# A change to a kernel

A Trainium2 kernel in Tile. Each change is traced through the code before it is run; then its result is given, and at the end why.

## The inputs

From the reference program:

~~~python
D_MODEL = 1024
BATCH = 1
SEQ = 128
DEPTH = 2
DEC_BATCH = 1
DEC_SEQ = 256
PAST_LEN = 128
GRID_W = 64
ATT_HEADS = 8
ATT_KV_HEADS = 2
ATT_GROUP = ATT_HEADS // ATT_KV_HEADS
HEAD_DIM = 64
WINDOW = 128
ATT_BLOCK = 128
ROPE_BASE = 10000.0
GLA_HEADS = 4
GLA_DK = 64
GLA_DV = 128
GLA_RANK = 16
GLA_TAU = 16.0
GLA_CHUNK = 64
POOL_GROUPS = 4
POOL_GROUP_DIM = 128
POOL_WINDOWS = (2, 4, 8, 16)
D_FF = -(-8 * D_MODEL // (3 * 256)) * 256
ATT_Q = ATT_HEADS * HEAD_DIM
ATT_KV = ATT_KV_HEADS * HEAD_DIM
GLA_QK = GLA_HEADS * GLA_DK
GLA_VW = GLA_HEADS * GLA_DV
POOL_W = POOL_GROUPS * POOL_GROUP_DIM
IN_SPLITS = (ATT_Q, ATT_KV, ATT_KV, GLA_QK, GLA_QK, GLA_VW, GLA_VW, GLA_RANK, GLA_RANK, POOL_W, D_MODEL, D_MODEL, D_MODEL)
IN_WIDTH = sum(IN_SPLITS)
EPS = 1e-6
NEG = -1e30
kernel_name = 'hybrid_dit_prefix_ctx_step'
_drawn_inputs = setup_inputs
def setup_inputs(seed: int = 0) -> dict:
    key = jax.random.key(seed)
    ks = jax.random.split(key, 32)
    f32 = jnp.float32
    nrm = lambda k, shape, s: jax.random.normal(k, shape, f32) * s
    gain = lambda k, shape: 1.0 + 0.02 * jax.random.normal(k, shape, f32)
    D = D_MODEL
    return {
        'x_prompt': nrm(ks[0], (BATCH, SEQ, D), 1.0),
        'x_sample': nrm(ks[1], (DEC_BATCH, DEC_SEQ, D), 1.0),
        'c': nrm(ks[2], (DEC_BATCH, D), 1.0),
        'cache_k': nrm(ks[3], (DEC_BATCH, DEPTH, PAST_LEN, ATT_KV_HEADS, HEAD_DIM), 1.0),
        'cache_v': nrm(ks[4], (DEC_BATCH, DEPTH, PAST_LEN, ATT_KV_HEADS, HEAD_DIM), 1.0),
        'state_gla': nrm(ks[5], (DEC_BATCH, DEPTH, 2, GLA_HEADS, GLA_DK, GLA_DV), 1.0),
        'c_ctx': nrm(ks[6], (D,), 1.0),
        'w_in': nrm(ks[7], (DEPTH, D, IN_WIDTH), D ** -0.5),
        'g_qn': gain(ks[8], (DEPTH, HEAD_DIM)),
        'g_kn': gain(ks[9], (DEPTH, HEAD_DIM)),
        'att_sink': nrm(ks[10], (DEPTH, ATT_HEADS), 0.5),
        'w_gate2': nrm(ks[11], (DEPTH, 2, GLA_RANK, GLA_QK), GLA_RANK ** -0.5),
        'b_gate2': nrm(ks[12], (DEPTH, 2, GLA_QK), 0.1),
        'g_gla_out': gain(ks[13], (DEPTH, GLA_DV)),
        'w_pool': nrm(ks[14], (DEPTH, POOL_GROUPS, POOL_GROUP_DIM, POOL_GROUP_DIM), POOL_GROUP_DIM ** -0.5),
        'pool_scale': 1.0 + 0.1 * jax.random.normal(ks[15], (DEPTH, POOL_W), f32),
        'w_br_a': nrm(ks[16], (DEPTH, ATT_Q, D), ATT_Q ** -0.5),
        'w_br_b': nrm(ks[17], (DEPTH, GLA_VW, D), GLA_VW ** -0.5),
        'w_br_c': nrm(ks[18], (DEPTH, POOL_W, D), POOL_W ** -0.5),
        'w_out': nrm(ks[19], (DEPTH, D, D), D ** -0.5),
        'g_norm1': gain(ks[20], (DEPTH, D)),
        'g_norm2': gain(ks[21], (DEPTH, D)),
        'w_mod': nrm(ks[22], (DEPTH, D, 6 * D), D ** -0.5),
        'b_mod': nrm(ks[23], (DEPTH, 6 * D), 0.02),
        'w_ff_gate': nrm(ks[24], (DEPTH, D, D_FF), D ** -0.5),
        'w_ff_up': nrm(ks[25], (DEPTH, D, D_FF), D ** -0.5),
        'w_ff_down': nrm(ks[26], (DEPTH, D_FF, D), D_FF ** -0.5),
    }
def setup_inputs(seed=0):
    import zlib
    import numpy as np
    out = dict(_drawn_inputs(seed))
    spreads = {}
    factors = {'state_gla': 4.734,
     'g_qn': 24.329,
     'att_sink': 64.0,
     'g_gla_out': 7.114,
     'g_norm1': 2.952,
     'g_norm2': 2.8}
    for name, (base, spread) in spreads.items():
        noise = np.random.default_rng([zlib.crc32(name.encode()), seed]).standard_normal(out[name].shape)
        drawn = base * np.exp(spread * noise) if base else spread * noise
        out[name] = __import__('jax').numpy.asarray(drawn.astype(out[name].dtype))
    for name, factor in factors.items():
        out[name] = (out[name] * factor).astype(out[name].dtype)
    return out
~~~

## The kernel

This version passes the check below. Parts that the changes do not touch are left out, as marked.

~~~python
from contextlib import ExitStack
import concourse.bass as bass
import concourse.tile as tile
from concourse import mybir
from concourse._compat import with_exitstack
F32 = mybir.dt.float32
F32R = mybir.dt.float32r
U8 = mybir.dt.uint8
AF = mybir.ActivationFunctionType
ALU = mybir.AluOpType
AX = mybir.AxisListType
D = 1024
KT = D // 128
TC = 128
T = 384
HW = 25 * 128
NF = 22
L = 2
EPS = 1e-6
GLA_DV = 128
LEVELS = (128, 64, 32, 16, 8, 4, 2)
SEG = ((0, 128), (128, 384))
C_KA, C_VA, C_QB, C_KB, C_VB, C_RB, C_GL, C_UC = 512, 640, 768, 1024, 1280, 1792, 2304, 2336
C_GA, C_GB, C_GC = 2848, 3872, 4896
V_BMOD, V_N1, V_N2, V_PS, V_GLA, V_QN, V_KN, V_BG, NV = 0, 48, 56, 64, 68, 69, 70, 71, 75
class Kern:
    def __init__(self, ctx, tc, a, o):
        self.tc, self.nc, self.a, self.o = tc, tc.nc, a, o
        pool = lambda n, b, **k: ctx.enter_context(tc.tile_pool(name=n, bufs=b, **k))
        self.sb = pool("sb", 1)
        self.ps = pool("ps", 1, space=bass.MemoryType.PSUM)
        self.units = []
        self.segs = []
        self.threads = []
        self.wt = {}
        self.raw = {}
        self.n_split = 0
        self.n_raw = 0
        self.n_held = 0
# ... lines 40 to 45 stand in the diff
        self.accq = []
        self.htmp = {}
        self.pool_sub = set()
        self.low = []
        self.pend = set()
        self.late = []
        self.mark = 0
        self.modT = {}
        self.modfin = {}
        self.vec = {}
        self.nctr = 0
        self.sa_i = 0
        self.held = []
    def nm(self, s):
        self.nctr += 1
        return f"{s}_{self.nctr}"
    def t(self, tag, shape, dt=F32, bufs=1):
        return self.sb.tile(shape, dt, tag=tag, name=self.nm(tag), bufs=bufs)
    def mid(self, i, shape, dt=F32):
        return self.t(f"m{i}", shape, dt)
    def ev(self):
        return self.t("ev", [128, T], bufs=4)
    def p(self, tag, shape=(128, 512), bufs=1):
        return self.ps.tile(list(shape), F32, tag=tag, name=self.nm(tag), bufs=bufs)
    def pd(self):
        return self.p("d", bufs=3)
    def psa(self, hold=False):
        while self.sa_i % 4 in self.held:
            self.sa_i += 1
        i = self.sa_i % 4
        self.sa_i += 1
        if hold:
            self.held.append(i)
        return self.p(f"s{i}")
    def psg(self):
        return self.psa(), self.psa()
    def unit(self, key, dma, split=1024, mid=None):
        self.units.append((key, dma, split, mid))
        self.ringpos.append(None if mid is not None else self.n_ring)
        self.n_ring += mid is None
        return len(self.units) - 1
    def seg(self, units, fn, ticks=1):
        self.segs.append((units, fn, ticks))
    def run_low(self):
        low, self.low = self.low, []
        for f in low:
            f()
        self.pend.clear()
    def room(self, r):
        m = self.units[r][3]
        if m is not None:
            return m not in self.mid_used or self.mid_used[m] in self.freed
        p = self.ringpos[r] - self.RAWB
        return p < 0 or self.ringpos.index(p) in self.freed
    def pump(self):
        nc = self.nc
        self.run_low()
        while True:
            moved = False
            r = self.n_raw
            if r < len(self.units) and self.room(r):
                m = self.units[r][3]
                if m is None:
                    w = self.t("raw", [128, 1024], bufs=self.RAWB)
                else:
                    w = self.t(m if isinstance(m, str) else f"m{m}", [128, 1024])
                    self.mid_used[m] = r
                self.raw[r] = w
                self.units[r][1](w)
                self.n_raw += 1
                moved = True
            s = self.n_split
            if s < min(self.n_raw, self.split_lim):
                n = self.units[s][2]
                if not n:
                    self.n_split += 1
                    moved = True
                elif self.n_held < (self.HB):
                    f = slice(0, n)
                    w = self.raw.pop(s)
# ... lines 126 to 140 left out
    def run(self):
        for units, fn, ticks in self.segs:
# ... lines 143 to 146 left out
            for u in units:
                if self.wt.pop(u, None):
                    self.n_held -= 1
                else:
                    self.raw.pop(u)
# ... lines 152 to 159 left out
    def tick(self, n=1):
        for _ in range(n):
# ... lines 162 to 173 left out
    def join(self, gen):
        self.flush()
        for _ in gen:
# ... lines 177 to 179 left out
    def mm3(self, ps, u, nk, xs, k0, first, last, col=0, width=128):
# ... lines 181 to 184 left out
        for w, xi in ((h, 0), (h, 1), (l, 0)):
            for k in range(nk):
                nc.tensor.matmul(ps, w[:, k * width + col:k * width + col + 128], xs[xi](k0 + k),
# ... lines 188 to 192 left out
    def mm_side(self, pss, us, xs, after=None, lag=1):
# ... lines 194 to 285 left out
    def plan_start(self, rows, row_fn):
# ... lines 287 to 318 left out
        def post(n):
            raw = st.pop(n)
# ... lines 321 to 334 left out
        for s in range(KT + 2):
            if s < KT:
                for v in range(2):
                    self.seg([um[s][v]], lambda u, s=s, v=v: mod(u, s, v), 0)
            self.seg([], lambda s=s: copy(s), 0)
            if s == 0:
                self.seg([], bcast, 0)
            if 1 <= s <= KT:
                self.seg([], lambda s=s: post(s - 1), 0)
            if s == 1:
                self.seg([], self.x_rest, 0)
            if s == 4:
                self.seg([], lambda: self.load_gl(0), 0)
            if s == 4:
                self.seg([], lambda: self.prep_vec(0, 1), 0)
            if s == 6:
                self.seg([], self.started_fn, 0)
            if s >= 2:
                self.seg([ur[s - 2]], lambda u, s=s: row_fn(u, s - 2))
    def setup(self):
# ... lines 355 to 357 left out
        self.dmask = t("dmask", [128, 32])
        nc.sync.dma_start(self.dmask, a["dmask"])
        self.amask = t("amask", [128, 2, 128])
        nc.sync.dma_start(self.amask, a["amask"])
        self.sink = t("sink", [128, L, 8])
        for l in range(L):
            nc.sync.dma_start(self.sink[:, l], a["att_sink"][l:l + 1].to_broadcast([128, 8]))
        for _ in range(8):
            yield
        self.masks = t("masks", [128, 5, 32], U8)
        nc.vector.tensor_copy(self.masks.rearrange("p a b -> p (a b)"), mf[:, 0:160])
        self.nsink = t("nsink", [128, L, 8])
        nc.vector.tensor_scalar(self.nsink, self.sink, -1.0, None, op0=ALU.mult)
    def more_vec(self, l):
        self.load_vec(l)
        for _ in range(8):
            yield
        for part in range(2):
            self.prep_vec(l, part)
    def prep_vec(self, l, part):
        nc = self.nc
        c0, c1 = ((0, V_N2), (V_N2, NV))[part]
        ps = self.psa()
        nc.tensor.transpose(ps[:, 0:c1 - c0], self.vraw[l, part], self.ident[0:c1 - c0, 0:c1 - c0])
        if part == 0:
            self.vec[l] = self.t(f"vec{l}", [128, NV])
        v = self.vec[l]
        nc.vector.tensor_copy(v[:, c0:c1], ps[:, 0:c1 - c0])
        if part:
            nc.vector.tensor_scalar(v[:, V_QN:V_QN + 1], v[:, V_QN:V_QN + 1], 0.125, None, op0=ALU.mult)
            nc.vector.tensor_scalar(v[:, V_GLA:V_GLA + 1], v[:, V_GLA:V_GLA + 1], 0.5, None, op0=ALU.mult)
    def load_vec(self, l):
        nc, a = self.nc, self.a
        rows = lambda x: x.rearrange("(k p) -> k p", p=128)
        v = self.vraw[l, 0] = self.t("pr", [V_N2, 128], bufs=4)
        nc.sync.dma_start(v[V_BMOD:V_BMOD + 48], rows(a["b_mod"][l]))
        nc.sync.dma_start(v[V_N1:V_N1 + 8], rows(a["g_norm1"][l]))
        v = self.vraw[l, 1] = self.t("pr", [NV - V_N2, 128], bufs=4)
        at = lambda i, n=1: v[i - V_N2:i - V_N2 + n]
        q = nc.gpsimd
        q.dma_start(at(V_N2, 8), rows(a["g_norm2"][l]))
        q.dma_start(at(V_PS, 4), rows(a["pool_scale"][l]))
        q.dma_start(at(V_GLA), a["g_gla_out"][l:l + 1])
        q.dma_start(at(V_BG, 4), a["b_gate2"][l].rearrange("d (h p) -> (d h) p", p=128))
        for i in range(2):
            q.dma_start(at(V_QN)[:, i * 64:i * 64 + 64], a["g_qn"][l:l + 1])
            q.dma_start(at(V_KN)[:, i * 64:i * 64 + 64], a["g_kn"][l:l + 1])
    def mod_vec(self, l, v):
        st = {}
        def step(kt, mid):
            def fn(u):
                nc = self.nc
                if kt == 0:
                    st["ps"] = self.p("m")[:, 0:256]
                for j in range(4):
                    nc.tensor.matmul(st["ps"][32 * j:32 * j + 32], self.sc[:, kt, :],
                                     self.raw[u][:, j * 256:j * 256 + 256],
                                     start=kt == 0, stop=kt == KT - 1, tile_position=(0, 32 * j))
                if kt == KT - 1:
                    self.modfin[l, v] = self.spawn(self.mod_fin(l, v, st["ps"]))
            return [self.mod_unit(l, v, kt, mid)], fn, 0
        return [lambda mid, kt=kt: step(kt, mid) for kt in range(KT)]
    def mod_unit(self, l, v, kt, mid=None):
        return self.unit(("mod", l, v, kt), lambda tl: self.nc.sync.dma_start(
            tl, self.a["w_mod"][l][kt * 128:kt * 128 + 128, v * D:v * D + D]), 0, mid)
    def mod_vec_acc(self, l, v):
        st = {}
        def step(kt):
            def fn(u):
                nc = self.nc
                if kt == 0:
                    st["acc"] = [self.t(n, [128, 1024]) for n in ("P", "A")]
                for c, acc in enumerate(st["acc"]):
                    s = self.sc[:, kt, c:c + 1]
                    if kt == 0:
                        nc.vector.tensor_scalar(acc, self.raw[u], s, None, op0=ALU.mult)
                    else:
                        nc.vector.scalar_tensor_tensor(out=acc, in0=self.raw[u], scalar=s, in1=acc,
                                                       op0=ALU.mult, op1=ALU.add)
                if kt == KT - 1:
# ... lines 438 to 445 stand in the diff
                    self.nc.tensor.matmul(ps[32 * j:32 * j + 32, 0:256], self.pick[:, 32 * c:32 * c + 32],
                                          acc[:, j * 256:j * 256 + 256], start=c == 0, stop=c == 1,
                                          tile_position=(0, 32 * j))
# ... lines 449 to 456 stand in the diff
        nc.scalar.activation(raw, ps[:, 0:256], AF.Copy)
        for _ in range(6):
            yield
        while l not in self.vec:
            yield
        pt = self.psa()
        for b in range(2):
            nc.tensor.transpose(pt[:, b * 128:b * 128 + 128], raw[:, b * 128:b * 128 + 128], self.ident)
        m = self.modT[l]
        p4 = pt[:, 0:256].rearrange("p (b j v) -> p j b v", b=2, j=4)
        dst = m[:, v * 8:v * 8 + 8, :].rearrange("p (j b) v -> p j b v", j=4)
        src = pt[:, 0:256].rearrange("p (b j v) -> p j b v", b=2, j=4)[:, :, :, 0:2]
        bm = self.vec[l][:, V_BMOD + v * 8:V_BMOD + v * 8 + 8].rearrange("p (j b) -> p j b", j=4)
        nc.vector.tensor_tensor(dst, p4[:, :, :, 0:2], bm.unsqueeze(3).to_broadcast([128, 4, 2, 2]), op=ALU.add)
        if v == 1:
            self.scale1(l, 8, V_N1)
        elif v == 4:
            self.scale1(l, 32, V_N2)
        elif v in (2, 5):
            nc.vector.tensor_scalar(m[:, v * 8:v * 8 + 8], m[:, v * 8:v * 8 + 8], 0.5, None, op0=ALU.mult)
    def scale1(self, l, f, vg):
        m = self.modT[l]
        self.nc.vector.scalar_tensor_tensor(
            out=m[:, f:f + 8], in0=m[:, f:f + 8], scalar=1.0,
            in1=self.vec[l][:, vg:vg + 8].unsqueeze(2).to_broadcast([128, 8, 2]),
            op0=ALU.add, op1=ALU.mult)
    def ssq_add(self, n):
        nc = self.nc
        if n == 0:
            self.ssq = self.t("ssq", [128, T])
            nc.scalar.activation(self.ssq, self.x[n], AF.Square)
            return
        sq = self.ev()
        nc.scalar.activation(sq, self.x[n], AF.Square)
        e = nc.gpsimd if n < KT - 1 else nc.vector
        e.tensor_tensor(self.ssq, self.ssq, sq, op=ALU.add)
    def rsqrt_n(self, y, ms, n, scale):
        for _ in self.rsqrt_g(y, ms, n, scale):
            pass
    def rsqrt_g(self, y, ms, n, scale, shape=lambda v: v):
        nc = self.nc
        r = self.t("rsmall", [128, 2, 48], bufs=1)
        v, t1 = r[:, 0, 0:n], r[:, 1, 0:n]
        nc.scalar.activation(shape(y), ms, AF.Sqrt, bias=self.cst[:, 0:1], scale=scale)
        yield
        nc.vector.tensor_scalar(shape(v), ms, scale, EPS, op0=ALU.mult, op1=ALU.add)
        nc.vector.reciprocal(y, y)
        nc.vector.tensor_tensor(t1, y, y, op=ALU.mult)
        nc.vector.tensor_tensor(t1, t1, v, op=ALU.mult)
        nc.vector.tensor_scalar(t1, t1, -0.5, 1.5, op0=ALU.mult, op1=ALU.add)
        nc.vector.tensor_tensor(y, y, t1, op=ALU.mult)
    def load_sqrt(self):
        self.nc.scalar.activation(self.t("rs4", [128, 3]), self.cst[:, 0:3], AF.Sqrt)
    def load_gl(self, l):
        self.glw = self.t("glw", [128, 8, 32])
        self.nc.gpsimd.dma_start(self.glw, self.a["w_in"][l][:, C_GL:C_GL + 32].rearrange("(k p) c -> p k c", p=128))
    def norm(self):
        nc = self.nc
        pm = self.psa()[:, 0:3]
        for c in range(3):
            nc.tensor.matmul(pm[:, c:c + 1], self.ssq[:, c * 128:c * 128 + 128], self.cst[:, 2:3])
        y = self.t("rs4", [128, 3])
        self.rsqrt_n(y, pm, 3, 1.0)
        one, dg = self.ones(), self.diag(y)
        yield
        ps = self.psa()[:, 0:T]
        nc.tensor.matmul(ps, one, dg)
        rs = self.t("ssq", [128, T])
        nc.scalar.activation(rs, ps, AF.Copy)
        yield rs
    def pre(self, l, n, fa, fb):
        nc, m = self.nc, self.modT[l]
        x, h, lo = self.x[n], self.hhw[n], self.hlw[n]
        for v, (c0, c1) in enumerate(SEG):
            nc.scalar.activation(h[:, c0:c1], x[:, c0:c1], AF.Copy, scale=m[:, fa + n, v:v + 1])
        nc.scalar.activation(h[:, T:T + 2], m[:, fb + n, :], AF.Copy)
        nc.gpsimd.tensor_tensor(lo[:, T:T + 2], m[:, fb + n, :], h[:, T:T + 2].bitcast(F32), op=ALU.subtract)
        def low():
            for v, (c0, c1) in enumerate(SEG):
                nc.vector.scalar_tensor_tensor(out=lo[:, c0:c1], in0=x[:, c0:c1], scalar=m[:, fa + n, v:v + 1],
# ... lines 537 to 583 left out
    def hn_c(self, l, n, fb):
        tmp = self.htmp.pop(n)
# ... lines 586 to 591 left out
    def hn_after(self, k, k0, l, fa, fb, rs, most=(1, 2)):
        if k < k0:
            return
        a = lambda n: n < KT and self.hn_a(l, n, fa, fb, rs)
        if k == k0:
# ... lines 597 to 599 left out
        for _ in range(KT if k == KT - 1 else most[k > k0]):
# ... lines 601 to 618 left out
        P = self.P = self.t("P", [128, 12, 129])
# ... lines 620 to 645 left out
    def gla(self, l, st):
        nc, P = self.nc, self.P
# ... lines 648 to 692 left out
        def products(li):
            B = LEVELS[li]
            E = lev.pop(li)
# ... lines 696 to 880 left out
    def attn(self, l, st):
# ... lines 882 to 969 left out
        def trans(u):
            blk, j, v = units[u]
            nk = 1 if blk == 0 else 3
            e = prob.pop(u)[0]
# ... lines 974 to 979 left out
        def pv(w):
            blk, j, _ = units[2 * w]
            vidx = (0,) if blk == 0 else (1, 2, 3)
            qs = slice(blk * 128, blk * 128 + 128)
            pT = pTs.pop(w)
# ... lines 985 to 1008 left out
    def pool_mix(self, l, st):
# ... lines 1010 to 1013 left out
        for g in range(4):
# ... lines 1015 to 1029 left out
            for _ in range(4):
# ... lines 1031 to 1039 left out
    def w_cols(self, w, c0, nk=KT, k0=0, width=128):
        src = w[k0 * 128:(k0 + nk) * 128, c0:c0 + width].rearrange("(k p) c -> p k c", p=128)
        return lambda tl: self.nc.sync.dma_start(
            tl[:, 0:nk * width].rearrange("p (k c) -> p k c", k=nk), src)
    def plan_layer(self, l):
# ... lines 1045 to 1069 left out
        def row_fn(u, k):
            if k == 0:
                st["z"] = [self.pd() for _ in range(3)] + [
# ... lines 1073 to 1129 left out
        else:
            for k in range(KT):
# ... lines 1132 to 1134 left out
                self.seg([u], lambda u, k=k: row_fn(u, k))
        def tile_seg(key, c0, evac, u=None):
# ... lines 1137 to 1140 left out
            self.seg([ucol(key, c0) if u is None else u], fn)
        self.seg([], begin2, 0)
# ... lines 1143 to 1173 left out
        for j in range(4):
# ... lines 1175 to 1190 left out
            self.seg([self.unit((l, "q", j), q_dma)], q_fn)
        vps = {}
        for s in range(4):
# ... lines 1194 to 1217 left out
            self.seg([self.unit((l, "vb", s), self.w_cols(w_in, C_VB, nk=2, k0=2 * s, width=512))], vb_fn)
# ... lines 1219 to 1242 left out
        def branch(name, wname, c_gate, before, xs, perm, finish, last=False):
            for n2 in range(4):
# ... lines 1245 to 1250 left out
                for i in range(2):
                    self.seg([ucol((name, "g", 2 * n2 + i), c_gate + (2 * n2 + i) * 128)],
# ... lines 1253 to 1274 left out
                self.seg([ub], b_fn)
# ... lines 1276 to 1330 left out
        self.seg([uo(0), uo(1)], out_first)
        for n in range(2, KT):
            def o_fn(u, n=n):
                ps = self.pd()
                self.mm3(ps[:, 0:T], u, KT, mix, 0, True, True)
                out_evac(n, ps[:, 0:T])
            self.seg([uo(n)], o_fn)
    def plan_ffn(self, l, final):
        nc, a = self.nc, self.a
        st = {"u": {}}
        ucol = lambda w, j: self.unit((l, w, j), self.w_cols(a[w][l], j * 128))
        def act_g(pg):
            tt = self.t("tt", [128, T], bufs=2)
            nc.scalar.activation(tt, pg, AF.Tanh, scale=0.5)
            self.late.append(lambda: nc.vector.scalar_tensor_tensor(
                out=tt, in0=tt, scalar=1.0, in1=pg, op0=ALU.add, op1=ALU.mult))
            return tt
        def act_u(j, tt, pu):
            if j % 4 == 0:
                g = j // 4
                if g < NF // 4:
                    st["u"][g] = (self.mid(2 * g, [128, 4, T], F32R), self.mid(2 * g + 1, [128, 4, T], F32R))
                else:
                    m = self.mid(2 * g, [128, 4, T], F32R)
                    st["u"][g] = (m[:, 0:2], m[:, 2:4])
            nc.vector.tensor_tensor(tt, tt, pu, op=ALU.mult)
            h, lo = st["u"][j // 4]
            self.split_out(h[:, j % 4, :], lo[:, j % 4, :], tt)
        def first(u, i):
            ps = st[i] = self.pd() if i else self.psa(hold=True)
            def after(k):
                if i == 0 and k == 4:
                    st["norm"] = self.norm()
                    next(st["norm"])
                if i == 1 and k == 2:
                    st["rs"] = next(st["norm"])
                    self.run_low()
                if i == 1:
                    self.hn_after(k, 3, l, 32, 24, st.get("rs"), (4, 1))
                if i == 1 and k == 3:
                    st["bb"] = self.t("rsmall", [128, 2, 2])
                    st["rest"] = self.post(st["t"][0], st[0], st["rs"], st["bb"][:, 0])
                    self.held.clear()
            if i == 1:
                st["t"] = self.t("kn", [128, T]), self.t("KA", [128, T])
            self.mm_side((ps[:, 0:T + 2],), (u,), self.xw, after, 0)
        def second(u0, u1):
            if not final:
                self.spawn(self.more_vec(l + 1))
            p = [self.pd()[:, 0:T] for _ in range(2)]
            def after(k):
                if k == 2:
                    st["rest1"] = self.post(st["t"][1], st[1], st["rs"], st["bb"][:, 1])
                if k == 4:
                    st["rest"]()
                    st["rest1"]()
                    self.load_tanh()
            self.mm_side(p, (u0, u1), self.xs, after)
            t1 = act_g(p[0])
            t0 = act_g(st["t"][0])
            def late():
                act_u(0, t0, st["t"][1])
                act_u(1, t1, p[1])
            self.late.append(late)
        for j in range(NF):
            ug, uu = ucol("w_ff_gate", j), ucol("w_ff_up", j)
            if j == 0:
                self.seg([ug], lambda u: first(u, 0))
                self.seg([uu], lambda u: first(u, 1))
            elif j == 1:
                self.seg([ug, uu], second)
            else:
                hold = {}
                def fg(u, hold=hold):
                    ps = self.pd()
                    self.mm3(ps[:, 0:T], u, KT, self.xs, 0, True, True)
                    hold[0] = act_g(ps[:, 0:T])
                def fu(u, j=j, hold=hold):
                    ps = self.pd()
                    self.mm3(ps[:, 0:T], u, KT, self.xs, 0, True, True)
                    act_u(j, hold[0], ps[:, 0:T])
                self.seg([ug], fg)
# ... lines 1413 to 1418 stand in the diff
            if not final and n == 6:
                self.seg([], lambda: self.load_gl(l + 1), 0)
            for k0, nk in ((0, 8), (8, 7), (15, 7)):
                u = self.unit((l, "fd", n, k0), self.w_cols(a["w_ff_down"][l], n * 128, nk=nk, k0=k0), nk * 128)
                def fn(u, n=n, k0=k0, nk=nk, hold=hold):
                    if k0 == 0:
                        self.flush()
                        hold[0] = self.pd()
                    ps = hold[0][:, 0:T]
                    self.mm3(ps, u, nk, us, k0, k0 == 0, k0 == 15)
                    if k0 == 15:
                        if n == 0:
                            self.join(self.modfin[l, 5])
                        self.residual(l, n, ps, 40)
                        if final:
                            g_ = self.spawn(self.out_tile(n))
                            if n == KT - 1:
                                self.join(g_)
                        else:
                            self.ssq_add(n)
                            st.setdefault("pre", []).append(n)
                            if n == 5:
                                self.load_sqrt()
                    if not final and n >= 4 and st["pre"]:
                        if not st.get("joined"):
                            st["joined"] = True
                            for v in range(2):
# ... lines 1446 to 1452 stand in the diff
            self.seg(*self.accq.pop(0)())
    def out_tile(self, n):
        nc = self.nc
        yield
        yield
        if n == 0:
            self.y = self.t("hh", [128, KT, 3, 128])
        y = self.y[:, n]
        ps = self.psa()
        for c in range(3):
            nc.tensor.transpose(ps[:, c * 128:c * 128 + 128], self.x[n][:, c * 128:c * 128 + 128], self.ident)
        nc.vector.tensor_copy(y.rearrange("p c d -> p (c d)"), ps[:, 0:T])
        cs = slice(n * 128, n * 128 + 128)
        nc.sync.dma_start(self.o["y_prompt"][0][:, cs], y[:, 0])
        nc.sync.dma_start(self.o["y_sample"][0].rearrange("(c p) d -> p c d", c=2)[:, :, cs], y[:, 1:3])
@with_exitstack
def tile_hybrid_dit_step(ctx: ExitStack, tc: tile.TileContext, a, o):
    k = Kern(ctx, tc, a, o)
# ... lines 1471 to 1481 stand in the diff
            assert not k.accq
        assert not k.fillq
        k.head()
        k.run()
_INS = ['x_prompt', 'x_sample', 'c', 'cache_k', 'cache_v', 'state_gla', 'c_ctx', 'w_in', 'g_qn', 'g_kn',
        'att_sink', 'w_gate2', 'b_gate2', 'g_gla_out', 'w_pool', 'pool_scale', 'w_br_a', 'w_br_b', 'w_br_c',
        'w_out', 'g_norm1', 'g_norm2', 'w_mod', 'b_mod', 'w_ff_gate', 'w_ff_up', 'w_ff_down']
_OUTS = [('y_prompt', (1, 128, 1024)), ('y_sample', (1, 256, 1024)), ('new_k', (1, 2, 128, 2, 64)),
         ('new_v', (1, 2, 128, 2, 64)), ('new_state_gla', (1, 2, 2, 4, 64, 128))]
def _constants():
    import numpy as np
    f = np.float32
    t = np.arange(256)
    inv = (f(10000.0) ** (-np.arange(16, dtype=f) / f(16))).astype(f)
    rope = np.zeros((128, 512), f)
    for p in range(128):
        d = p % 64
        pos = ((t // 64) if d < 32 else (t % 64)).astype(f)
        ang = (pos * inv[d % 16]).astype(f)
        rope[p, 0:256] = np.cos(ang)
        rope[p, 256:512] = np.sin(ang) * (f(-1) if d % 32 < 16 else f(1))
    lmask = np.zeros((128, 5, 32), f)
    s = np.arange(128)[:, None] % 32
    u = np.arange(32)[None, :]
    for i, B in enumerate((32, 16, 8, 4, 2)):
        lmask[:, i] = (s // B == u // B) & ((s % B < B // 2) != (u % B < B // 2))
    lmask = lmask.reshape(128, 160)
    dmask = (2.0 * (s == u)).astype(f)
    a = np.arange(128)[:, None]
    m = np.arange(128)[None, :]
    amask = np.zeros((128, 2, 128), f)
    amask[:, 0] = np.where(m <= a, 0.0, -1e30)
    amask[:, 1] = np.where(m >= a, 0.0, -1e30)
    invc = np.zeros((1, 4 * 384), f)
    for g in range(4):
        w = 2 << g
        for c0, n in ((0, 128), (128, 256)):
            tt = np.arange(n)
            cnt = np.clip(tt - w // 2 + w, 0, n) - np.clip(tt - w // 2, 0, n)
            invc[0, g * 384 + c0:g * 384 + c0 + n] = f(1.0) / cnt.astype(f)
    return {'ident': np.eye(128, dtype=f), 'rope': rope, 'lmask': lmask, 'dmask': dmask, 'amask': amask,
            'invc': invc}
def kernel(**inputs):
    import numpy as _np
    import concourse.bacc as _bacc
    import concourse.tile as _tile
    from concourse import mybir as _mybir
    from concourse.bass_utils import run_bass_kernel_spmd as _run
    nc = _bacc.Bacc("TRN2", target_bir_lowering=False, num_devices=1)
    arrays, a, o = {}, {}, {}
    src = {n: _np.ascontiguousarray(inputs[n]) for n in _INS}
    src.update(_constants())
    for name, v in src.items():
        arrays[f"in_{name}_dram"] = v
        a[name] = nc.dram_tensor(f"in_{name}_dram", v.shape, _mybir.dt.from_np(v.dtype), kind="ExternalInput").ap()
    for name, shape in _OUTS:
        o[name] = nc.dram_tensor(f"out_{name}_dram", shape, F32, kind="ExternalOutput").ap()
    with _tile.TileContext(nc) as tc:
        tile_hybrid_dit_step(tc, a, o)
    r = _run(nc, [arrays], core_ids=[0])
    return tuple(r.results[0][f"out_{name}_dram"] for name, _ in _OUTS)
~~~

## The check

Each version is built for the chip and then run in the instruction-level simulator with its race detector on. The run must end, and the outputs must be finite and agree with the reference within bounds. A version can fail by a data race, a semaphore race, a deadlock, NaN or inf, wrong values, a read of memory that it has not written, or a refusal by the build. The simulator fills memory that was never written with NaN and refuses most reads of bytes that still belong to an earlier tile. Tile gives a tile its slot at its first write; tiles of one tag take their slots in the order in which the code first writes them, while other ready work may be reordered; a deadlock over slots is found when the kernel is built.

## Change 1, to the kernel above

~~~diff
--- before.py
+++ after.py
@@ -40,6 +40,7 @@
         self.freed = set()
         self.ringpos = []
         self.n_ring = 0
+        self.n_fill = 0
         self.split_lim = 0
         self.mid_used = {}
         self.fillq = []
@@ -438,8 +439,7 @@
                     self.modfin[l, v] = self.spawn(fin())
             return [self.mod_unit(l, v, kt)], fn, 0
         def fin():
-            for _ in range(5):
-                yield
+            yield
             ps = self.psa()
             for c, acc in enumerate(st["acc"]):
                 for j in range(4):
@@ -449,8 +449,11 @@
             yield from self.mod_fin(l, v, ps)
         return [lambda kt=kt: step(kt) for kt in range(KT)]
     def filler(self):
-        if self.fillq:
-            self.seg(*self.fillq.pop(0)(None))
+        self.n_fill += 1
+        if self.n_fill % 2 == 0:
+            for f in self.fillq[:2]:
+                self.seg(*f(None))
+            del self.fillq[:2]
     def mod_fin(self, l, v, ps):
         nc = self.nc
         raw = self.t("modraw", [128, 256])
@@ -1413,6 +1416,8 @@
                 self.seg([uu], fu)
             if j > 1:
                 self.acc_step()
+                if not final and j % 5 == 0 and len(self.accq) % KT:
+                    self.acc_step()
         us = tuple((lambda k, z=z: st["u"][k // 4][z][:, k % 4, :]) for z in range(2))
         for n in range(KT):
             hold = {}
@@ -1446,7 +1451,7 @@
                                 self.join(self.modfin[l + 1, v])
                         self.pre(l + 1, st["pre"].pop(0), 8, 0)
                 self.seg([u], fn)
-                if (n * 3 + k0 // 7) % 2:
+                if (n * 3 + k0 // 7) % 4:
                     self.acc_step()
     def acc_step(self):
         if self.accq:
@@ -1471,11 +1476,11 @@
     k.RAWB, k.HB = 4, 3
     with tc.manual_schedule():
         for l in range(L):
-            for v in (2, 4, 3) if l == 0 else (4, 3):
+            for v in (2, 4, 3) if l == 0 else (3,):
                 k.fillq += k.mod_vec(l, v)
         for l in range(L):
             k.plan_layer(l)
-            for ll, v in ((l, 5), (l + 1, 1), (l + 1, 0), (l + 1, 2)):
+            for ll, v in ((l, 5), (l + 1, 1), (l + 1, 0), (l + 1, 2), (l + 1, 4)):
                 if ll < L:
                     k.accq += k.mod_vec_acc(ll, v)
             k.plan_ffn(l, l + 1 == L)
~~~

### Trace

1. The diff, hunk by hunk.
   - `self.n_fill = 0` is a new Python counter.
   - `fin()` yields once instead of five times before its `psa()` matmuls read the `P` and `A` accumulators.
   - `filler()` does nothing on odd calls and plans two `fillq` steps on even calls (raw ring, PSUM tag `m`).
   - `plan_ffn` gains an extra `acc_step` when `j % 5 == 0` and `len(self.accq) % KT` is non-zero.
   - The down loop takes `acc_step` at index%4 != 0 instead of at odd indices.
   - Modulation vector (1,4) moves from `fillq` to the end of layer 0's `accq`.
   No shape, bank or tile size changes.

2. Does `accq` drain? Layer 0 queues five vectors of 8 steps: (0,5), (1,1), (1,0), (1,2), (1,4), 40 in all. j=2..5 pops 4 and leaves 36; 36%8=4, so the extra pop leaves 35. j=6..10 leaves 30; 30%8=6, extra, 29. j=11..15 leaves 24; 24%8=0, no extra. j=16..20 leaves 19; 19%8=3, extra, 18. j=21 leaves 17. The down loop's index `n * 3 + k0 // 7` runs 0..23 (8//7=1, 15//7=2), and 18 of those are non-zero mod 4, so 17 pops fit with one spare. The last pop is at index 22. `assert not k.accq` holds. Layer 1 queues only (1,5), 8 steps against at least 20 calls.

3. Group boundaries under the new pacing. Group 1 is j=2..8 with the extra at 5. Group 2 is j=9..15. Group 3 is j=16..21, the extra at 20, and down index 1 (6+1+1=8). Group 4 is indices 2,3,5,6,7,9,10,11. Group 5 is 13,14,15,17,18,19,21,22. An extra pop is refused when a group has just ended, so it never opens a group right behind the previous one.

4. Are the joined vectors ready? `self.modfin[l, 5]` is joined at n=0, k0=15 (index 2), and (0,5) ended at j=8. The `range(2)` join for (1,0) and (1,1) first runs at n=4 (index 12); (1,1) ended at j=15 and (1,0) at index 1. Both keys exist by then, since segments run in planned order.

5. Can a new `P`/`A` accumulator meet unread data of the old one? Both tags have one slot, and kt=0 writes a fresh pair. If that write is issued before `fin`'s matmuls on the old pair, the slot waits on later instructions. Gaps: j=8→9 and j=15→16 hold two tick-carrying segments, index 11→13 also two (fd12, fd13), and index 1→2 only one (fd2). In the old code the boundary j=9→10 had two segments for five yields, and index 7→9 likewise. The new code asks one yield of one segment. `tick`, `spawn` and part of `mm3` are left out, so the exact number of resumptions is not visible.

6. Pressing the index 1→2 gap. If the old order required `fin` to pass within two segments, five yields needed at least five resumptions, at least two or three a segment, and one yield needs one or two. If instead the old reads were issued after the new write, then the DVE write waited while PE went on to the reads, and the new code issues them sooner. Fd2 also runs `join`, which calls `self.flush()`. Either reading leaves the new requirement lighter than the old one.

7. After layer 0, `P` is taken again as `[128, 12, 129]`. The last group ends at index 22 with one yield, followed by fd23; formerly it ended at index 23 with five yields. The reads of the last accumulator are issued earlier than before, which is the safe direction for that reuse.

8. Does one yield expose an unfinished accumulator? The DVE `scalar_tensor_tensor` of kt=7 is issued before `spawn(fin())`; Tile records the RAW dependency and the matmul waits for it. Operands are unchanged: fp32 `pick` and `acc`, output 32 partitions × 256 columns in one bank, column tile 32j. The two c passes of one j are issued as start then stop, but the c loop is outer: c=0 starts quadrants 0..3, c=1 accumulates in each. The Trainium skill's PSUM page says `first_mm` clears only the quadrants written, so the four groups in one bank do not disturb each other.

9. `modraw` (one slot) between `mod_fin`s: raw is written, then six yields and `while l not in self.vec`, then transposes. Acc groups end at j=8, j=15, index 1, 11, 22, so they are many segments apart, more than six yields over 7 to 11 segments. Layer 1's `vec` comes from `more_vec(1)`, spawned in `second` (j=1), with 8 yields, before (1,1) ends at j=15.

10. `filler`. With N calls, 2·floor(N/2) steps are planned. The old queue held 40 steps and the assertion needed it empty; the new one holds 32. Layer 0's thresholds, 8 for (0,2) and 24 for all three, are even, so N calls at or past a threshold still meet it if only `filler` pops. Pairs are (0,1)..(6,7), so kt=7 and the next kt=0 never share a pair, and the `m` bank's copy has two calls' worth of ticks. Whether left-out code also pops `fillq` singly cannot be seen.

11. Could (1,3) finish in layer 0 and hold `modraw` while `vec[1]` is missing? It would need 32 calls there. The old code would have finished (1,4) at the same count, with the same wait and the same later `modraw` writers. That count is therefore likely no new risk.

12. Raw ring: each `acc_step` creates its unit and segment together, after the neighbouring `fd` or `ff` segment, so unit order equals use order. Two adjacent unsplit units occupy two of four ring places, and each is freed at its own use; the earliest needed unit always has room once its predecessor four back is freed. In `filler` too, unit and segment are made together.

13. (1,4)'s effects: `fin` ends in `mod_fin`, which writes `modT[1]` columns 32..39 and calls `scale1(1, 32, V_N2)`. `vec[1]` part 1 follows part 0 in `more_vec` without a yield, so `V_N2` is written well before index 22. The consumers are in layer 1, far later; `modfin[1, 4]` exists under the same key.

14. Weighing: no step reaches a failure. The riskiest new access is group 4's first write of `P`/`A` after one segment, closed by the drop to a lone `yield` in `fin`, a lighter demand than five yields over two segments. What remains is the unseen `tick`/`spawn` and other `fillq` users. The forecast is a pass.

Verdict before the run: it passes the check (chance of passing: 77 in 100).

### Result

The version passed the check. It also gave the right result on a Trainium2 chip.

## Why change 1 passed

A near version deadlocked:

~~~text
DeadlockException: Deadlock detected!
Tile P_915_5636 (needed by I-5638, InstTensorScalarPtr from kernel.py::434) is waiting for a slot of tag 'P' of pool 'sb' (bufs=1); all of that tag's slots are held by P_846_5176.
Tile raw_921_5647 (needed by I-5648, InstDMACopy from kernel.py::422) is waiting for a slot of tag 'raw' of pool 'sb' (bufs=4); all of that tag's slots are held by raw_904_5562, raw_914_5634, raw_917_5640, raw_920_5645.
If the tiles on a line above must be live at the same time, raise bufs= for their tag or give some of them another tag.
  line 1545, in kernel: with _tile.TileContext(nc) as tc:
~~~

From that version to this one:

~~~diff
--- before.py
+++ after.py
@@ -440,6 +440,5 @@
             return [self.mod_unit(l, v, kt)], fn, 0
         def fin():
-            for _ in range(5):
-                yield
+            yield
             ps = self.psa()
             for c, acc in enumerate(st["acc"]):
@@ -1418,5 +1417,5 @@
             if j > 1:
                 self.acc_step()
-                if not final and j % 5 == 0:
+                if not final and j % 5 == 0 and len(self.accq) % KT:
                     self.acc_step()
         us = tuple((lambda k, z=z: st["u"][k // 4][z][:, k % 4, :]) for z in range(2))
@@ -1453,5 +1452,5 @@
                         self.pre(l + 1, st["pre"].pop(0), 8, 0)
                 self.seg([u], fn)
-                if (n * 3 + k0 // 7) % 3:
+                if (n * 3 + k0 // 7) % 4:
                     self.acc_step()
     def acc_step(self):
~~~

The place most easily broken is the one-slot `P`/`A` pair. At `kt == 0` the step takes a fresh pair, while the old pair is released only after `fin()`'s matmuls have read it, so the next group's first write waits for those reads, and if it is issued before them, nothing on PE ahead of them may depend on work behind that write on DVE.

The near version shows the failure. There the extra `acc_step` at `j % 5 == 0` was unconditional. j=2 to 15 with extras at 5 and 10 make 16 pops, so the extra at j=15 is the 17th and opens a new group directly behind step 16. Accumulator segments carry `ticks` 0, so no ticking segment separates spawning `fin()`, then with five yields, from the write. The message agrees: `P_915_5636` waits for `P_846_5176`, and `raw_921` then finds its ring full. It names no j; j=15 is the likely boundary.

`len(self.accq) % KT` refuses that extra, since 24 steps remain there. The tightest remaining gap is down index 1 to 2, with one ticking segment; the single `yield` lets `fin()` read in time. Five yields at that gap: not run. The rule comes from the message and the code: a one-slot tag cannot be rewritten until its old tile's readers have finished. The chip result is stated separately.

The trace in hindsight. Steps 3 and 5 decided it: step 3 saw that an extra is refused when a group has just ended, and step 5 found the one-segment gap at index 1 to 2. Step 9 is false in "7 to 11 segments": between group ends lie 14 (j=8 to 15), 14 (j=15 to index 1), 10 and 11 ticking segments, so 10 to 14. Step 6's alternative, that the old reads could come after the new write while PE "went on to the reads", does not hold at every gap: at the near run's j=15 such an order likely deadlocked. Its resumption counts rested on the left-out `tick` and `spawn`, as did step 10 on unseen pops of `fillq`. The pass settles that one yield suffices at index 1 to 2 and that the queues drain.

To carry over. When steps that share a one-slot accumulator are re-paced, count the pops to each group boundary and check that enough ticking segments remain there for the delayed reader's yields before the next group's first write.
